# A change to a kernel

A Trainium2 kernel in raw Bass. Each change is traced through the code before it is run; then its result is given, and at the end why.

## The inputs

From the reference program:

~~~python
D_MODEL = 1024
BATCH = 1
SEQ = 1024
DEPTH = 1
GRID_W = 64
HEAD_DIM = 64
D_MIX = D_MODEL
A_HEADS = 8
A_KV_HEADS = 2
B_HEADS = 8
A_WIDTH = A_HEADS * HEAD_DIM
A_KV_WIDTH = A_KV_HEADS * HEAD_DIM
B_WIDTH = B_HEADS * HEAD_DIM
SPLITS = (A_WIDTH, A_KV_WIDTH, A_KV_WIDTH, A_WIDTH, B_WIDTH, B_WIDTH, B_WIDTH, B_WIDTH)
D_IN = sum(SPLITS)
Q_BLOCK = 128
AXIS_DIM = HEAD_DIM // 2
ROPE_PAIRS = AXIS_DIM // 2
ROPE_THETA = 10000.0
NA_KH = 8
NA_KW = 16
NA_COL_BLOCK = 16
NA_BAND = NA_COL_BLOCK + NA_KW
EPS = 1e-6
D_DN = 512
DN_HEADS = 4
DN_HEAD_DIM = 128
CONV_WIDTH = 4
CHUNK = 64
D_ATT = 512
ATT_HEADS = 8
ATT_HEAD_DIM = 64
DILATED_PATTERNS = ((128, 1), (512, 4), (2048, 16))
N_BUCKETS = 32
MAX_DISTANCE = 2048
D_MIX_2 = D_DN + D_ATT
D_IN_2 = 4 * D_DN + 2 * DN_HEADS + 4 * D_ATT
_drawn_inputs = setup_inputs
def setup_inputs(seed=0):
    out = dict(first_inputs(seed))
    for name, value in second_inputs(seed + 1).items():
        if name != "x":
            out[name + "_2"] = value
    return out
def setup_inputs(seed=0):
    import zlib
    import numpy as np
    out = dict(_drawn_inputs(seed))
    spreads = {}
    factors = {'norm_gain': 8.0,
     'q_norm_a': 8.0,
     'k_norm_a': 8.0,
     'na_rpb': 8.0,
     'q_norm_w_2': 8.0,
     'k_norm_w_2': 8.0,
     'rel_bias_2': 3.013}
    for name, (base, spread) in spreads.items():
        noise = np.random.default_rng([zlib.crc32(name.encode()), seed]).standard_normal(out[name].shape)
        drawn = base * np.exp(spread * noise) if base else spread * noise
        out[name] = __import__('jax').numpy.asarray(drawn.astype(out[name].dtype))
    for name, factor in factors.items():
        out[name] = (out[name] * factor).astype(out[name].dtype)
    return out
~~~

## The kernel

This version passes the check below. Parts that the changes do not touch are left out, as marked.

~~~python
from contextlib import ExitStack
import numpy as np
import concourse.bass as bass
from concourse import mybir
F32 = mybir.dt.float32
F32R = mybir.dt.float32r
ACT = mybir.ActivationFunctionType
ALU = mybir.AluOpType
AX = mybir.AxisListType
P = 128
SEQ = 1024
NT = SEQ // P
D = 1024
KT = D // P
HD = 64
# ... lines 16 to 21 left out
GRID_W, ROWS = 64, 16
# ... lines 23 to 30 left out
ATT_HEADS = 8
# ... lines 32 to 37 left out
        self.nc, self.ctx, self.owned, self.side = nc, ctx, [], side
# ... lines 39 to 44 left out
    def sb(self, name, shape, dt=F32):
        return self.ctx.enter_context(self.nc.sbuf_tensor(name, shape, dt, side=self.side))
    def psum(self, name, shape=(P, 8, 512)):
        return self.ctx.enter_context(self.nc.psum_tensor(name, list(shape), F32))
    def sem(self, name):
        self.owned.append(self.nc.alloc_semaphore(name))
        return self.owned[-1]
    def sems(self, name, n):
        return [self.sem(f"{name}{i}") for i in range(n)]
def rows(ap, t, c0=0, c1=None):
# ... lines 55 to 59 left out
class Turner:
    def __init__(self, nc, k, tag, h, ident, hT_hi, hT_lo, ps, banks, h_ready):
        self.nc, self.ident, self.ps, self.banks = nc, ident, ps, banks
# ... lines 63 to 83 left out
    def split_lo(self, dve, t):
        for half in range(2):
            dve.wait_ge(self.hi_ready, 2 * t + half + 1)
            self.nc.vector.tensor_tensor(self.part(t, half, self.hT_lo),
                                         self.ps[:, self.banks[half], :].rearrange("p (k c) -> p k c", k=4),
                                         self.part(t, half, self.hT_hi).bitcast(F32),
                                         ALU.subtract).then_inc(self.lo_ready, 1)
class Norm(Turner):
    def __init__(self, nc, k, tag, x_dram, gain_dram, ident, hT_hi, hT_lo, ps, x_ring, h_ring, gain):
        super().__init__(nc, k, tag, lambda t: h_ring[t % 2], ident, hT_hi, hT_lo, ps, (6, 7), k.sem(tag + "h_ready"))
# ... lines 94 to 137 left out
        self.col0, self.width, self.by, self.chan, self.dst = col0, width, by, chan, dst
        self.spill, self.at, self.silu, self.scale = spill, at, silu, scale
        self.before = before
# ... lines 141 to 143 left out
class Projection:
    RING = 3
    LAG = 3
    def __init__(self, nc, k, tag, w_dram, chunks, hT_hi, hT_lo, ps, norm, more=0, banks=(0, 1, 2, 3, 4, 5)):
        self.norm, self.banks = norm, banks
        self.nc, self.w_dram, self.chunks, self.hi, self.lo, self.ps = nc, w_dram, chunks, hT_hi, hT_lo, ps
# ... lines 150 to 178 left out
    def load_half(self, sp, h):
        ch, kt = self.chunks[0], KT // 2
        src = self.w_dram[h * kt * P:(h + 1) * kt * P, ch.col0:ch.col0 + ch.total].rearrange("(k p) n -> p k n", p=P)
        sp.dma_start(self.raw[:, h * kt:(h + 1) * kt, 0:ch.total], src).then_inc(self.w_loaded if h else self.half_loaded, 16)
    def load_quarter(self, sp, q):
        ch, kt = self.chunks[0], KT // 4
        src = self.w_dram[q * kt * P:(q + 1) * kt * P, ch.col0:ch.col0 + ch.total].rearrange("(k p) n -> p k n", p=P)
        sp.dma_start(self.raw[:, q * kt:(q + 1) * kt, 0:ch.total], src).then_inc(self.w_loaded if q == 3 else self.quarters_loaded, 16)
    def load(self, sp, c):
# ... lines 188 to 190 left out
        src = self.w_dram[:, ch.col0:ch.col0 + ch.total].rearrange("(k p) n -> p k n", p=P)
        sp.dma_start(self.raw[:, :, 0:ch.total], src).then_inc(self.w_loaded, 16)
# ... lines 193 to 198 left out
    def sync(self, sp, also=None):
# ... lines 200 to 209 left out
    def split_hi(self, act, c):
# ... lines 211 to 216 left out
        self.nc.scalar.copy(self.w_hi[:, c % 2, :, 0:w], self.raw[:, :, 0:w]).then_inc(self.w_hi_ready, 1)
    def split_half_hi(self, act, h):
        kt = slice(h * KT // 2, (h + 1) * KT // 2)
        act.wait_ge(self.w_loaded if h else self.half_loaded, 16)
        self.nc.scalar.copy(self.w_hi[:, 0, kt, :], self.raw[:, kt, :]).then_inc(self.w_hi_ready, 1)
    def split_half_lo(self, dve, h):
        kt = slice(h * KT // 2, (h + 1) * KT // 2)
        dve.wait_ge(self.w_hi_ready, h + 1)
        self.nc.vector.tensor_tensor(self.w_lo[:, 0, kt, :], self.raw[:, kt, :], self.w_hi[:, 0, kt, :].bitcast(F32),
                                     ALU.subtract).then_inc(self.w_lo_ready, 1)
    def split_lo(self, eng, ops, c):
        w = self.chunks[c].total
        eng.wait_ge(self.w_hi_ready, c + self.halves)
        ops.tensor_tensor(self.w_lo[:, c % 2, :, 0:w], self.raw[:, :, 0:w],
                                     self.w_hi[:, c % 2, :, 0:w].bitcast(F32), ALU.subtract).then_inc(self.w_lo_ready, 1)
# ... lines 232 to 234 left out
    def multiply(self, pe, c, j, between=None):
# ... lines 236 to 243 left out
        for kt in range(KT):
# ... lines 245 to 247 left out
            if ch.chan:
                tile, half = j // 2, j % 2
                cols, toks = slice(tile * P, (tile + 1) * P), slice(half * 512, half * 512 + 512)
# ... lines 251 to 266 left out
    def empty(self, eng, by, c, j):
        ch, n = self.chunks[c], self.number[c, j]
        eng.wait_ge(self.job_done, n + 1)
        src = self.ps[:, self.bank(n), 0:512 if ch.chan else ch.width]
        if ch.spill is not None:
# ... lines 272 to 274 left out
            dst = self.stage[:, m % self.RING, 0:ch.width]
        else:
            if ch.before is not None:
                ch.before(eng, j)
            dst = ch.dst(j)
# ... lines 280 to 337 left out
class QueryTurns:
    def __init__(self, nc, g, k, ps, bank):
        self.nc, self.g, self.ps, self.bank = nc, g, ps, bank
        self.units = [(t, h) for t in range(NT) for h in range(A_HEADS)]
        self.hi = k.sb("a_q_hi", [P, 2, 4 * P], F32R)
        self.lo = k.sb("a_q_lo", [P, 2, 4 * P], F32R)
        self.twice = k.sb("a_q_twice", [P, 2, 4, 2, HD])
        self.doubled = k.sem("a_q_doubled")
# ... lines 346 to 348 left out
        self.scores_ready = k.sem("a_scores_ready")
    def double(self, pool, grp):
        t, h = self.units[4 * grp]
        if grp >= 2:
            pool.wait_ge(self.transposed, grp - 1)
        src = self.g.qkv_a[:, t, h * HD:(h + 4) * HD].rearrange("p (h d) -> p h d", d=HD)
        self.nc.gpsimd.tensor_copy(self.twice[:, grp % 2, :, :, :],
                                   src.unsqueeze(2).to_broadcast([P, 4, 2, HD])).then_inc(self.doubled, 1)
    def turn(self, pe, grp):
        pe.wait_ge(self.doubled, grp + 1)
# ... lines 359 to 364 left out
    def high(self, act, grp):
        act.wait_ge(self.transposed, grp + 1)
        if grp >= 2:
            act.wait_ge(self.scores_ready, 4 * (grp - 1))
        self.nc.scalar.copy(self.hi[:, grp % 2, :], self.ps[:, self.bank, :]).then_inc(self.hi_ready, 1)
    def low(self, dve, grp):
        dve.wait_ge(self.hi_ready, grp + 1)
        self.nc.vector.tensor_tensor(self.lo[:, grp % 2, :], self.ps[:, self.bank, :], self.hi[:, grp % 2, :].bitcast(F32),
                                     ALU.subtract).then_inc(self.lo_ready, 1)
def project_1_part(nc, g, k, ps, hT_hi, hT_lo, q_turns):
# ... lines 375 to 408 left out
    def sync(sp):
        norm.load(sp, 0)
        norm.load_gain(sp)
        sp.dma_start(g.ident[:, :], g.ident_d).then_inc(g.ident_loaded, 16)
# ... lines 413 to 425 left out
        W = 4 * RIDX * NA_LINE
# ... lines 427 to 431 left out
    def gpsimd(pool):
        pr.gpsimd(pool, 2, KEYS_AT + 1)
        pool.wait_ge(roped, NT)
        for n in range(2 * A_KV):
# ... lines 436 to 438 left out
            src = qkv[:, 4 * half:4 * half + 4, 512 + kv * HD:512 + (kv + 1) * HD]
            nc.gpsimd.tensor_copy(k_twice[:, n % 2, :, :, :],
                                  src.unsqueeze(2).to_broadcast([P, 4, 2, HD])).then_inc(k_doubled, 1)
# ... lines 442 to 472 left out
    def vector(dve):
# ... lines 474 to 520 left out
        for n in range(2 * A_KV):
            kv, half = n // 2, n % 2
            dve.wait_ge(k_transposed, n + 1)
            both = g.kk[:, kv, half * 512:half * 512 + 512]
            step(nc.vector.tensor_copy(both, ps[:, 6 + n % 2, :]))
            lo = g.kk[HD:P, kv, half * 512:half * 512 + 512]
            nc.vector.tensor_tensor(lo, ps[HD:P, 6 + n % 2, :], lo.bitcast(F32), ALU.subtract).then_inc(kk_ready, 1)
# ... lines 528 to 531 left out
    part = Part(sync, gpsimd, tensor, scalar, vector, {"k_transposed": k_transposed, "kk_ready": kk_ready})
    part.projection = pr
    return part
def attention_a_part(nc, g, k, ps, q_turns, before, pt_aside, front):
# ... lines 536 to 539 left out
    q_hi, q_lo = q_turns.hi, q_turns.lo
    v = k.sb("a_v", [P, A_KV, NT, 2, HD], F32R)
    def prob(u):
        return g.tok[:, 4 * (u % 2):4 * (u % 2) + 4, 768:1024]
    pt_hi, pt_lo = ([k.sb(f"a_pt_{n}0", [P, NT, 4 * P], F32R)] + aside for n, aside in (("hi", pt_aside[0::2]), ("lo", pt_aside[1::2])))
# ... lines 545 to 549 left out
    q_lo_ready, scores_ready = q_turns.lo_ready, q_turns.scores_ready
# ... lines 551 to 580 left out
    def split_v(pool, kv):
        v0 = 640 + kv * HD
        src = g.qkv_a[:, :, v0:v0 + HD]
        nc.gpsimd.tensor_copy(v[:, kv, :, 0, :], src).then_inc(v_hi_ready, 1)
        pool.wait_ge(v_hi_ready, kv + 1)
        nc.gpsimd.tensor_tensor(v[:, kv, :, 1, :], src, v[:, kv, :, 0, :].bitcast(F32),
                                ALU.subtract).then_inc(v_lo_ready, 1)
# ... lines 588 to 601 left out
    def tensor(pe):
        def scores(u):
# ... lines 604 to 615 left out
            last.then_inc(scores_ready, 1)
# ... lines 617 to 668 left out
    def vector(dve):
        def row_max(u):
            dve.wait_ge(scores_ready, u + 1)
            s = ps[:, 2 * (u % 2):2 * (u % 2) + 2, :].rearrange("p b n -> p (b n)")
            nc.vector.tensor_reduce(stat[:, 0, u:u + 1], s, AX.X, ALU.max, negate=True).then_inc(max_ready, 1)
        def probs_low(u, half):
            grp, i = u // 4, u % 4
            dve.wait_ge(pt_hi_ready, 2 * u + half + 1)
            nc.vector.tensor_tensor(part(pt_lo, grp, half, i), ps[:, 4 + half, :].rearrange("p (c q) -> p c q", c=4),
                                    part(pt_hi, grp, half, i).bitcast(F32), ALU.subtract).then_inc(pt_lo_ready, 1)
# ... lines 679 to 683 left out
        def add_halves(grp):
# ... lines 685 to 689 left out
            both = ps[:, out_bank(grp), :].rearrange("p (h x d) -> p h d x", x=2, d=HD)
            nc.vector.tensor_reduce(halves_sum[:, grp % 2, :, :], both, AX.X, ALU.add).then_inc(halves_added, 1)
# ... lines 692 to 744 left out
def stage_first(nc, g, near):
    with ExitStack() as ctx:
        k = Kit(nc, ctx)
        ps = k.psum("f_ps")
# ... lines 749 to 763 left out
        def _(sp):
# ... lines 765 to 767 left out
        def _(pool):
# ... lines 769 to 771 left out
        def _(pe):
# ... lines 773 to 775 left out
        def _(act):
# ... lines 777 to 779 left out
        def _(dve):
# ... lines 781 to 783 left out
class NearFront:
    SLOTS = 4
    W = NA_KH * GRID_W
# ... lines 787 to 791 left out
        self.prob = k.sb("b_prob", [P, 2, self.W + 2 * GRID_W])
        self.prob_t = k.sb("b_prob_t", [P, 2, 5 * P])
        self.v = k.sb("b_v", [P, NT, 512])
        self.v_loaded = g.b_v_loaded
    def signals(self, k):
        self.zeroed = k.sem("b_zeroed")
        self.placed = k.sem("b_first_placed")
        self.high_ready = k.sem("b_first_high_ready")
        self.low_ready = k.sem("b_first_low_ready")
    def place(self, pool, u, placed, count):
        p, r = u // ROWS, u % ROWS
        for i in range(2):
            half = slice(i * HD, (i + 1) * HD)
            q = self.g.qbT[half, p, r * GRID_W:(r + 1) * GRID_W]
            hi = self.q_diag[half, u % self.SLOTS, 0, half]
            self.nc.gpsimd.tensor_copy(hi, q).then_inc(placed, 1)
            pool.wait_ge(placed, count + 2 * i + 1)
            self.nc.gpsimd.tensor_tensor(self.q_diag[half, u % self.SLOTS, 1, half], q, hi.bitcast(F32),
                                         ALU.subtract).then_inc(placed, 1)
# ... lines 811 to 824 left out
    def scalar(self, act):
        self.keys_high(0).then_inc(self.high_ready, 1)
    def vector(self, dve):
        dve.wait_ge(self.high_ready, 1)
        self.keys_low(0).then_inc(self.low_ready, 1)
def neighbourhood_part(nc, g, k, ps, w_hi, w_lo, front):
# ... lines 831 to 834 left out
    W = NA_KH * GRID_W
    v, v_loaded = front.v, front.v_loaded
    q_diag, k_hi, k_lo, prob, prob_t = front.q_diag, front.k_hi, front.k_lo, front.prob, front.prob_t
# ... lines 838 to 842 left out
    scores_ready = k.sem("b_scores_ready")
# ... lines 844 to 858 left out
    def send(sp, p, r0, r1):
        sp.wait_ge(out_stored, 2 * (ROWS * p + r1))
        for i in range(2):
            h = 2 * p + i
            dst = g.out_b[:, h * HD:(h + 1) * HD].rearrange("(r c) d -> c r d", c=GRID_W)[:, r0:r1, :]
            sp.dma_start(dst, out[i * HD:(i + 1) * HD, p % 2, r0:r1, :]).then_inc(pair_sent[p % 2], 16)
# ... lines 865 to 873 left out
    def gpsimd(pool):
        for u in range(front.SLOTS, n_units):
            pool.wait_ge(scores_ready, u - front.SLOTS + 1)
            front.place(pool, u, q_placed, 4 * (u - front.SLOTS))
    def tensor(pe, op):
        def scores(u):
# ... lines 880 to 887 left out
            hi, lo = (t[:, p % 2, r0 * GRID_W:r0 * GRID_W + W] for t in (k_hi, k_lo))
            nc.tensor.matmul(ps[:, u % 2, :], q_diag[:, u % 4, 0, :], hi, start=True, stop=False)
            nc.tensor.matmul(ps[:, u % 2, :], q_diag[:, u % 4, 0, :], lo, start=False, stop=False)
            nc.tensor.matmul(ps[:, u % 2, :], q_diag[:, u % 4, 1, :], hi, start=False, stop=True).then_inc(scores_ready, 1)
        def turn_probs(u):
            _, _, tiles, c0 = window(units[u][1])
# ... lines 894 to 905 left out
        def values(u):
            p, r = units[u]
            _, t0, tiles, _ = window(r)
# ... lines 909 to 932 left out
    def vector(dve):
        def bias_and_max(u):
            p, r = units[u]
            first = window(r)[0] - r + NA_KH - 1
            dve.wait_ge(scores_ready, u + 1)
# ... lines 938 to 977 left out
    def scalar(act):
# ... lines 979 to 983 left out
        def empty_first(u):
# ... lines 985 to 987 left out
            nc.scalar.copy(prob_t[:, u % 2, 0:2 * P], ps[:, 2 * (u % 2) + 2, 0:2 * P]).then_inc(pt_first_ready, 1)
        def empty_second(u):
            n = window(units[u][1])[2] - 2
            act.wait_ge(turned_second, u + 1)
            nc.scalar.copy(prob_t[:, u % 2, 2 * P:(2 + n) * P], ps[:, 2 * (u % 2) + 3, 0:n * P]).then_inc(pt_second_by[1], 1)
        def keys_high(p):
            if p >= 2:
                act.wait_ge(scores_ready, ROWS * (p - 1))
# ... lines 996 to 1010 left out
class WeightSplit:
    def __init__(self, nc, k, tag, w_dram, w_hi, w_lo, raw=None, other=None):
        self.nc, self.w_dram, self.hi, self.lo = nc, w_dram, w_hi, w_lo
# ... lines 1014 to 1022 left out
    def split_hi(self, eng, copy, kt):
        eng.wait_ge(self.loaded[kt % 2], 8 * self.counted + 16 * (kt // 2 + 1))
        copy(self.hi[:, kt, :], self.raw[:, kt % 2, :]).then_inc(self.hi_ready, 1)
    def split_lo(self, eng, ops, kt):
        eng.wait_ge(self.hi_ready, self.counted + kt + 1)
        ops.tensor_tensor(self.lo[:, kt, :], self.raw[:, kt % 2, :], self.hi[:, kt, :].bitcast(F32),
                                     ALU.subtract).then_inc(self.lo_ready, 1)
class OutProjection:
    def __init__(self, nc, k, tag, g, ps, w_hi, w_lo, mixed, mixed_ready, hi, lo, other=None):
        self.nc, self.g, self.ps, self.w_hi, self.w_lo = nc, g, ps, w_hi, w_lo
        self.mixed, self.mixed_ready = mixed, mixed_ready
        self.swaps = False
        self.hi, self.lo = hi, lo
# ... lines 1036 to 1041 left out
    def turn(self, pe, t):
        for half in range(2):
# ... lines 1044 to 1047 left out
            for j in range(4):
                c = 4 * half + j
                last = self.nc.tensor.transpose(self.ps[:, n % 4, j * P:(j + 1) * P],
                                                self.mixed[:, t % 2, c * P:(c + 1) * P], self.g.ident[:, :])
            last.then_inc(self.half_turned, 1)
    def multiply(self, pe, t):
        pe.wait_ge(self.lo_ready, self.counted + 2 * t + 2)
        for half in range(2):
# ... lines 1056 to 1058 left out
            cols = slice(half * 512, half * 512 + 512)
            for kt in range(KT):
                hi, lo = self.hi[:, t % 2, kt, :], self.lo[:, t % 2, kt, :]
                for i, (a, b) in enumerate(((hi, self.w_hi), (hi, self.w_lo), (lo, self.w_hi))):
                    last = self.nc.tensor.matmul(self.ps[:, 4 + n % 4, :], a, b[:, kt, cols],
# ... lines 1064 to 1076 left out
    def split_hi(self, act, t):
        for half in range(2):
# ... lines 1079 to 1082 left out
            self.nc.scalar.copy(self.part(self.hi, n), self.turned(n)).then_inc(self.hi_ready, 1)
    def split_lo(self, dve, t):
        for half in range(2):
            n = 2 * t + half
            dve.wait_ge(self.hi_ready, self.counted + n + 1)
            self.nc.vector.tensor_tensor(self.part(self.lo, n), self.turned(n), self.part(self.hi, n).bitcast(F32),
                                         ALU.subtract).then_inc(self.lo_ready, 1)
    def add_half(self, dve, t, half, y, x):
        n = 2 * t + half
        cols = slice(half * 512, half * 512 + 512)
        dve.wait_ge(self.job_done, self.counted + n + 1)
        self.nc.vector.tensor_tensor(y[:, cols], self.ps[:, 4 + n % 4, :], x[:, cols],
# ... lines 1095 to 1098 left out
class BiasLine:
    LINE = SEQ + P
    def __init__(self, k, nc, line_dram, onehot_d, rel_d, ps, banks, onehot_at, line_at):
        self.nc, self.line_dram, self.onehot_d, self.rel_d, self.ps = nc, line_dram, onehot_d, rel_d, ps
        self.banks = banks
        self.onehot = self.piece(onehot_at, 33)
        self.line = self.piece(line_at, ATT_HEADS)
        self.rel = k.sb("bl_rel", [33, ATT_HEADS])
# ... lines 1107 to 1118 left out
    def tensor(self, pe):
        pe.wait_ge(self.loaded, 32)
        for p in range(3):
            if p >= 2:
                pe.wait_ge(self.third_copied, p - 1)
            self.nc.tensor.matmul(self.ps[0:ATT_HEADS, self.banks[p % 2], 0:self.LINE // 3], self.rel[:, :],
                                  self.onehot[:, p, :], start=True, stop=True).then_inc(self.third_ready, 1)
    def vector(self, dve):
        for p in range(3):
            dve.wait_ge(self.third_ready, p + 1)
            self.nc.vector.tensor_copy(self.line[:, p, :],
                                       self.ps[0:ATT_HEADS, self.banks[p % 2], 0:self.LINE // 3]).then_inc(self.third_copied, 1)
class Gates:
# ... lines 1132 to 1148 left out
        self.upper, self.ps, self.bank = upper, ps, bank
# ... lines 1150 to 1184 left out
    def vector(self, dve):
# ... lines 1186 to 1198 left out
        step(nc.vector.tensor_tensor(sc[:, 2], a_in, sc[:, 7, 0, :].unsqueeze(1).to_broadcast([P, NT, DN_HEADS]), ALU.add))
# ... lines 1200 to 1206 left out
        step(nc.vector.tensor_tensor(sc[:, 2], sc[:, 2], sc[:, 6, 0, :].unsqueeze(1).to_broadcast([P, NT, DN_HEADS]), ALU.mult))
# ... lines 1208 to 1216 left out
def project_part(nc, g, k, ps, w_hi, w_lo, gates, near, send):
    att_tok = g.tok
# ... lines 1219 to 1240 left out
    conv_in = k.sb("conv_in", [P, 2, SEQ + 3])
    conv_y = k.sb("conv_y", [P, 2, SEQ])
# ... lines 1243 to 1260 left out
    att = [Chunk(AQ2 + c * CW, CW, "act", dst=lambda t, c=c: att_tok[:, t, c * CW:(c + 1) * CW]) for c in range(4)]
# ... lines 1262 to 1265 left out
    def conv_chunk(i):
# ... lines 1267 to 1272 left out
        def dst(j):
# ... lines 1274 to 1276 left out
        return Chunk(col, CW, "act", chan=True, dst=dst, before=before)
# ... lines 1278 to 1280 left out
    turner = Turner(nc, k, "n2_", lambda t: att_tok[:, t, :], g.ident, w_hi, w_lo, ps, TURN, h_ready)
# ... lines 1282 to 1344 left out
    def gpsimd(pool):
        def mix(t):
            pool.wait_ge(gate_loaded[t % 2], 16 * (t // 2 + 1))
            nc.gpsimd.tensor_tensor(gate[:, t % 2, 0:512], att_tok[:, t, 0:512], gate[:, t % 2, 0:512],
# ... lines 1349 to 1402 left out
    def scalar(act):
# ... lines 1404 to 1413 left out
        def silu(n):
# ... lines 1415 to 1418 left out
            dst = g.vT[:, n, :] if n < 4 else g.kT[:, slots[n] - 4, :] if slots[n] >= 4 else g.qT[:, slots[n], :]
            nc.scalar.activation(dst, conv_y[:, n % 2, :], ACT.Silu).then_inc(silu_done, 1)
            if n >= 4:
                act.wait_ge(silu_done, n + 1)
                nc.scalar.activation(conv_y[:, n % 2, :], dst, ACT.Square).then_inc(squared, 1)
# ... lines 1424 to 1469 left out
    def vector(dve):
# ... lines 1471 to 1480 left out
        def scale(t, i):
# ... lines 1482 to 1487 left out
            dst, by, ready = (yt, final_gain, y_ready) if i == 0 else (att_tok[:, t, :], gain2, h_ready)
            nc.vector.scalar_tensor_tensor(dst, yt, stat[:, i, 3, t:t + 1], by, ALU.mult, ALU.mult).then_inc(ready, 1)
# ... lines 1490 to 1497 left out
        last = NT - 1
# ... lines 1499 to 1513 left out
        for t in range(NT):
            dve.wait_ge(pr.emptied["act"], 3 * NT + t + 1)
            x = att_tok[:, t, :]
# ... lines 1517 to 1522 left out
        q_rstd = head_stat[:, 1, :].rearrange("p (t h) -> p t h", h=16)[:, :, 0:ATT_HEADS]
        step(nc.vector.tensor_scalar(q_rstd, q_rstd, HD ** -0.5, None, ALU.mult))
        dve.wait_ge(consts_loaded, 32)
        for t in range(NT):
            x = att_tok[:, t, :].rearrange("p (h d) -> p h d", d=HD)
            step(nc.vector.tensor_tensor(x, x, head_stat[:, 1, t * 16:(t + 1) * 16].unsqueeze(2).to_broadcast([P, 16, HD]),
                                         ALU.mult))
            x4 = att_tok[:, t, :].rearrange("p (w h d) -> p w h d", w=2, d=HD)
            nc.vector.tensor_tensor(x4, x4, gain[:, :, :].unsqueeze(2).to_broadcast([P, 2, 8, HD]),
# ... lines 1532 to 1534 left out
        for n in range(12):
# ... lines 1536 to 1544 left out
            step(nc.vector.tensor_scalar(acc, conv_in[:, n % 2, 3:3 + SEQ], conv_w[:, s, 3:4], None, ALU.mult))
            for i in (2, 1, 0):
                taps = nc.vector.scalar_tensor_tensor(acc, conv_in[:, n % 2, i:i + SEQ], conv_w[:, s, i:i + 1], acc,
# ... lines 1548 to 1563 left out
def delta_part(nc, g, k, ps, gates, projection):
# ... lines 1565 to 1578 left out
    S = k.sb("d_S", [P, H4, P])
# ... lines 1580 to 1687 left out
    def tensor(pe, following):
        class front:
            @staticmethod
            def keys(t):
# ... lines 1692 to 1696 left out
                for h in range(H4):
                    last = nc.tensor.transpose(bank(1)[:, h, :], g.kT[:, h, t * P:(t + 1) * P], g.ident[:, :])
                last.then_inc(s["kt_ready"], 1)
            @staticmethod
            def values(t):
                if t >= 3:
                    pe.wait_ge(s["S_ready"], 2 * (t - 2))
                for h in range(H4):
                    last = nc.tensor.transpose(bank(2)[:, h, :], g.vT[:, h, t * P:(t + 1) * P], g.ident[:, :])
# ... lines 1706 to 1719 left out
            def khat_turn(t):
                pe.wait_ge(s["khat_ready"], t + 1)
                for h in range(H4):
                    last = nc.tensor.transpose(bank(1)[:, h, :], khat[:, h, :], g.ident[:, :])
# ... lines 1724 to 1836 left out
    def vector(dve, following):
        class front:
            @staticmethod
            def ends(t):
# ... lines 1841 to 1843 left out
                nc.vector.tensor_tensor(tl[:, :], gch[:, t % 2, :, CHUNK - 1], gc[:, t, :], ALU.subtract).then_inc(s["ends_ready"], 1)
            @staticmethod
            def keys(t):
# ... lines 1847 to 1852 left out
                nc.vector.tensor_tensor(khat[:, :, :], bank(1), rk.unsqueeze(2).to_broadcast([P, H4, P]),
                                        ALU.mult).then_inc(s["khat_ready"], 1)
            @staticmethod
            def values(t):
# ... lines 1857 to 1859 left out
                nc.vector.tensor_tensor(vb[:, t % 2, :, :], bank(2), beta[:, t, :].unsqueeze(2).to_broadcast([P, H4, P]),
# ... lines 1861 to 1881 left out
            def attn(t):
                dve.wait_ge(s["level_masked"], LEVELS * t + 1)
                nc.vector.tensor_tensor(T[:, t % 2, :, :], levels[:, LEVELS + 1, :].unsqueeze(1).to_broadcast([P, H4, CHUNK]),
                                        Al[:, t % 2, 0, :, :], ALU.subtract).then_inc(s["T0_ready"], 1)
# ... lines 1886 to 1894 left out
        class inv:
# ... lines 1896 to 1899 left out
            def update(t, l):
                m = (LEVELS - 1) * t + l - 1
                dve.wait_ge(s["dX_ready"], m + 1)
                nc.vector.tensor_tensor(X[:, t % 2, :, :], X[:, t % 2, :, :], own(4), ALU.subtract).then_inc(s["X_ready"], 1)
# ... lines 1904 to 1912 left out
        class rec:
            @staticmethod
            def read(t, c):
# ... lines 1916 to 1921 left out
                nc.vector.tensor_tensor(vnew[r, :, :], u[r, t % 2, :, :], bank(6 + c)[r, :, :], ALU.subtract).then_inc(s["vnew_ready"], 1)
# ... lines 1923 to 1950 left out
    def scalar(act, following):
        class front:
# ... lines 1953 to 1976 left out
            def khat_turn(t):
# ... lines 1978 to 1980 left out
                nc.scalar.copy(khatT[:, :, :], bank(1)).then_inc(s["khatT_ready"], 1)
# ... lines 1982 to 2003 left out
        class inv:
            @staticmethod
            def z(t, l):
# ... lines 2007 to 2010 left out
                nc.scalar.copy(Z[:, :, :], own(3)).then_inc(s["Z_copied"], 1)
# ... lines 2012 to 2020 left out
            def apply_u(t):
# ... lines 2022 to 2024 left out
                nc.scalar.copy(u[:, t % 2, :, :], bank(1)).then_inc(s["u_copied"], 1)
            @staticmethod
            def apply_w(t):
# ... lines 2028 to 2031 left out
                nc.scalar.copy(w_cols, ps[:, 5:8:2, 0:H4 * CHUNK].rearrange("p c (h j) -> p h c j", h=H4)).then_inc(s["w_copied"], 1)
        class rec:
            @staticmethod
            def read(t, c):
# ... lines 2036 to 2040 left out
                nc.scalar.copy(oq[other, :, :], bank(6 + c)[other, :, :]).then_inc(s["oq_ready"], 1)
# ... lines 2042 to 2053 left out
    def gpsimd(pool, following):
        def over_heads(m):
            return m.unsqueeze(1).to_broadcast([P, H4, CHUNK])
        def per_row(col, width=P):
            return col.unsqueeze(2).to_broadcast([P, H4, width])
# ... lines 2059 to 2158 left out
    part = Part(sync, gpsimd, tensor, scalar, vector, s)
    part.sync_rest = sync_rest
    return part
ORDER = (7, 0, 6, 1, 5, 2, 4, 3)
def causal_part(nc, g, k, ps, w_hi, w_lo, delta):
    units = [(h, i) for h in range(ATT_HEADS) for i in ORDER]
# ... lines 2165 to 2177 stand in the diff
    low_ready = k.sem("c_low_ready")
    scores_ready = k.sem("c_scores_ready")
    max_ready = k.sem("c_max_ready")
    prob_ready = k.sem("c_prob_ready")
    pt_by = {"act": k.sem("c_pt_by_act"), "dve": k.sem("c_pt_by_dve")}
    out_ready = k.sem("c_out_ready")
    recip_ready = k.sem("c_recip_ready")
    out_stored = k.sem("c_out_stored")
    def blocks(u):
        return units[u][1] + 1
# ... lines 2188 to 2201 stand in the diff
        return sum(emptier(*job) == by for job in turns[:turn_number[u, piece] + 1])
    def wait_emptied(eng, u, piece):
        by = emptier(u, piece)
# ... lines 2205 to 2212 stand in the diff
                sp.wait_ge(max_ready, NT * (h - 1))
            band = bass.AP(tensor=g.line.tensor, offset=h * BiasLine.LINE, ap=[[1, P], [1, SEQ]])
            sp.dma_start(table[:, h % 2, :], band).then_inc(table_loaded[h % 2], 16)
        load_table(0)
        sp.wait_ge(delta.s["kt_ready"], NT)
        sp.dma_start(v[:, :, :], g.v_att.rearrange("(t p) c -> p t c", p=P)).then_inc(v_loaded, 16)
        sp.wait_ge(delta.s["o_summed"], NT)
        load_table(1)
        ws.load(sp, 0)
        ws.load(sp, 1)
        for h in range(2, ATT_HEADS):
# ... lines 2224 to 2275 stand in the diff
            for piece, (first, end) in enumerate(pieces(u)):
                n = turn_number[u, piece]
                if n >= 2:
                    wait_emptied(pe, *turns[n - 2])
                for j in range(first, end):
                    last = nc.tensor.transpose(ps[:, 4 + n % 2, (j - first) * P:(j - first + 1) * P],
                                               prob[:, u % 3, j * P:(j + 1) * P], g.ident[:, :])
                last.then_inc(turned, 1)
        def values(u):
# ... lines 2285 to 2291 left out
            for j in range(blocks(u)):
                for q in range(2):
                    last = nc.tensor.matmul(ps[q * HD:(q + 1) * HD, 6 + u % 2, 0:HD],
                                            prob_t[:, u % 3, j * P + q * HD:j * P + (q + 1) * HD],
                                            v[:, j, h * HD:(h + 1) * HD], start=(j == 0), stop=(j == blocks(u) - 1))
            last.then_inc(out_ready, 1)
        for _ in range(4):
            yield
# ... lines 2300 to 2303 left out
        for part in range(4):
            turn_prep(0, part)
            yield
        scores(0)
        scores(1)
        for u in range(n_units):
            if u + 2 < n_units:
                scores(u + 2)
# ... lines 2312 to 2319 stand in the diff
        values(n_units - 2)
        pe.wait_ge(max_ready, n_units)
        out.turn(pe, 0)
# ... lines 2323 to 2337 stand in the diff
            dve.wait_ge(scores_ready, u + 1)
            if u % NT == 0:
                dve.wait_ge(table_loaded[h % 2], 16 * (h // 2 + 1))
            if u >= 3:
                dve.wait_ge(turned, turns_through(u - 3))
            s = ps[:, score_bank(u):score_bank(u) + 2, :].rearrange("p b n -> p (b n)")[:, 0:width]
            nc.vector.tensor_tensor_reduce(prob[:, u % 3, 0:width], s, table[:, h % 2, width - 1::-1],
                                           -1.0, -NEG, ALU.add, ALU.min, stat[:, 0, u:u + 1]).then_inc(max_ready, 1)
        def empty(u):
            for piece, (first, end) in enumerate(pieces(u)):
                n = turn_number[u, piece]
                if emptier(u, piece) == "dve":
# ... lines 2350 to 2352 left out
                    nc.vector.tensor_copy(prob_t[:, u % 3, first * P:end * P],
                                          ps[:, 4 + n % 2, 0:(end - first) * P]).then_inc(pt_by["dve"], 1)
        def store(u):
# ... lines 2356 to 2360 left out
            nc.vector.tensor_scalar(g.att_tok[:, i, h * HD:(h + 1) * HD], ps[:, 6 + u % 2, 0:HD], stat[:, 2, u:u + 1],
                                    None, ALU.mult).then_inc(out_stored, 1)
        for _ in range(4):
            yield
        for part in range(4):
            low(0, part)
            yield
# ... lines 2368 to 2370 left out
        yield
        out.factors(dve)
        for u in range(n_units):
# ... lines 2374 to 2376 left out
                out.mix(dve, 0)
            if u == n_units - 1:
                out.mix(dve, 1)
            if u >= 3:
                store(u - 3)
# ... lines 2382 to 2399 stand in the diff
            nc.scalar.activation(s, s, ACT.Exp, bias=stat[:, 0, u:u + 1], scale=-1.0,
                                 accum_out=stat[:, 1, u:u + 1]).then_inc(prob_ready, 1)
        def empty(u):
            for piece, (first, end) in enumerate(pieces(u)):
                n = turn_number[u, piece]
                if emptier(u, piece) == "act":
# ... lines 2406 to 2408 left out
                    nc.scalar.copy(prob_t[:, u % 3, first * P:end * P],
                                   ps[:, 4 + n % 2, 0:(end - first) * P]).then_inc(pt_by["act"], 1)
        for _ in range(4):
            yield
        for part in range(4):
            high(0, part)
            yield
        exponentials(0)
        exponentials(1)
        for u in range(n_units):
# ... lines 2419 to 2426 stand in the diff
    return Part(sync, gpsimd, tensor, scalar, vector, {"max_ready": max_ready, "out_ready": out_ready, "weights_low": ws.lo_ready,
                                                          "out_stored": out_stored})
class First:
    def __init__(self, op, gate_loaded, b_loaded, x_loaded, weights):
        self.op, self.gate_loaded, self.b_loaded, self.x_loaded, self.weights = op, gate_loaded, b_loaded, x_loaded, weights
class Out2:
    pass
def out_2_part(nc, g, k, ps, w_hi, w_lo, causal, first):
    N = ATT_HEADS * NT
    gate = g.c_raw[:, 0, :].rearrange("p (n c) -> p n c", n=2)
    z = g.c_raw[:, 1, :].rearrange("p (n c) -> p n c", n=2)
    x, y, mixed = g.c_prob_t, g.c_prob, g.c_table
    mT_hi, mT_lo = (t[:, :, :].rearrange("p a (k c) -> p a k c", k=KT) for t in (g.c_q_hi, g.c_q_lo))
# ... lines 2440 to 2489 left out
    def gpsimd(pool):
# ... lines 2491 to 2498 left out
        for t in range(NT):
# ... lines 2500 to 2502 left out
            src = g.vT[:, :, t * P:(t + 1) * P]
            if t >= 2:
                pool.wait_ge(op.half_turned, op.counted + 2 * (t - 1))
            step(nc.gpsimd.tensor_tensor(m, src, fac[:, 3, t, :].unsqueeze(2).to_broadcast([P, DN_HEADS, DK]), ALU.mult))
            step(nc.gpsimd.tensor_tensor(m, m, norm_w[:, :].unsqueeze(1).to_broadcast([P, DN_HEADS, DK]), ALU.mult))
# ... lines 2508 to 2541 left out
    def mix(dve, t):
        if t >= 2:
            dve.wait_ge(op.half_turned, op.counted + 2 * (t - 1))
        dve.wait_ge(causal.s["out_stored"], N - NT + ORDER.index(t) + 1)
        dve.wait_ge(gate_loaded[t % 2], LOADED + 16 * (t // 2 + 1))
        nc.vector.tensor_tensor(mixed[:, t % 2, 512:D], g.att_tok[:, t, 0:512], gate[:, t % 2, :],
# ... lines 2548 to 2563 left out
def stage_second(nc, g, w_hi, w_lo, out_weights, near_ctx, front):
    with ExitStack() as ctx:
        k = Kit(nc, ctx)
        ps = k.psum("s_ps")
# ... lines 2568 to 2572 left out
        values = Kit(nc, ctx, clears=False, side="right")
        g.vT = values.sb("vT", [P, 4, SEQ])
        heads_ctx = ctx.enter_context(ExitStack())
        heads = Kit(nc, heads_ctx, clears=False, side="right")
        with ExitStack() as turned:
            t = Kit(nc, turned, clears=False, side="right")
            g.mT_hi = t.sb("o1_mT_hi", [P, 2, KT, P], F32R)
            g.mT_lo = t.sb("o1_mT_lo", [P, 2, KT, P], F32R)
        g.kT = heads.sb("kT", [P, 4, SEQ])
        g.qT = heads.sb("qT", [P, 4, SEQ])
        with ExitStack() as early_ctx:
            early = Kit(nc, early_ctx, clears=False)
            gates = g.gates
            project, projection = project_part(nc, g, early, ps, w_hi, w_lo, gates, near, send)
            k.owned += early.owned
        out_weights.close()
        heads_ctx.close()
        with ExitStack() as delta_ctx:
# ... lines 2591 to 2596 stand in the diff
        w_hi = k.sb("w_out2_hi", [P, KT, D], F32R)
        w_lo = k.sb("w_out2_lo", [P, KT, D], F32R)
        g.c_prob = k.sb("c_prob", [P, 3, SEQ])
        g.c_prob_t = k.sb("c_prob_t", [P, 3, SEQ])
        g.c_stat = k.sb("c_stat", [P, 3, ATT_HEADS * NT])
        g.o2_norm_w = k.sb("o2_norm_w", [P, DK])
        g.o2_fac = k.sb("o2_fac", [P, 4, NT, DN_HEADS])
        k.sb("c_margin", [P, 512])
        g.osq = k.sb("d_osq", [P, DN_HEADS, P])
# ... lines 2606 to 2612 stand in the diff
        out = out_2_part(nc, g, k, ps, w_hi, w_lo, causal, projection.first)
        block = ctx.enter_context(nc.Block())
        @block.sync
        def _(sp):
            near.sync(sp)
            project.sync(sp, delta)
# ... lines 2619 to 2622 left out
        def _(pool):
# ... lines 2624 to 2627 left out
            for _ in rest:
# ... lines 2629 to 2631 left out
        def _(pe):
# ... lines 2633 to 2636 left out
            for _ in rest:
# ... lines 2638 to 2640 left out
        def _(act):
# ... lines 2642 to 2645 left out
            for _ in rest:
# ... lines 2647 to 2649 left out
        def _(dve):
# ... lines 2651 to 2654 left out
            for _ in rest:
# ... lines 2656 to 2672 left out
    same = i // CHUNK == j // CHUNK
# ... lines 2674 to 2679 left out
def second_inputs(f, everywhere):
    rel = np.ones((33, ATT_HEADS), np.float32)
# ... lines 2682 to 2688 left out
def second_arrays(nc, g):
# ... lines 2690 to 2696 left out
    g.v_att, g.gate2, g.z = (scratch("s_" + n, (SEQ, 512)) for n in ("v_att", "gate2", "z"))
    g.line = scratch("s_line", (ATT_HEADS, BiasLine.LINE))
# ... lines 2699 to 2701 left out
def build(nc, g):
    def scratch(name, shape):
        return nc.dram_tensor(name, list(shape), F32, kind=g.scratch_kind).ap()
    g.gate1 = scratch("s_gate1", (SEQ, D))
    g.vb = scratch("s_vb", (SEQ, 512))
    g.out_b = scratch("s_out_b", (SEQ, 512))
    g.x1 = scratch("s_x1", (SEQ, D))
    with ExitStack() as top:
        whole = Kit(nc, top, clears=False)
        g.ident = whole.sb("ident", [P, P])
# ... lines 2712 to 2718 left out
        g.att_tok = g.tok
# ... lines 2720 to 2723 left out
        first = Kit(nc, near_ctx, clears=False, side="right")
        g.na_table = first.sb("na_table", [P, 4 * RIDX, GRID_W])
        g.qbT = first.sb("qbT", [P, 4, SEQ])
        g.kbT = first.sb("kbT", [P, 4, SEQ])
        g.kk = first.sb("kk", [P, A_KV, SEQ], F32R)
# ... lines 2729 to 2731 left out
        both = Kit(nc, out_weights, clears=False)
        w_hi = both.sb("w_out_hi", [P, KT, D], F32R)
        w_lo = both.sb("w_out_lo", [P, KT, D], F32R)
        stage_second(nc, g, w_hi, w_lo, out_weights, near_ctx, front)
def shape_constants():
    t = np.arange(SEQ)
# ... lines 2738 to 2759 left out
    at = GRID_W - NA_KW
# ... lines 2761 to 2767 left out
def kernel(**inputs):
# ... lines 2769 to 2774 left out
    g.out = nc.dram_tensor("out", [SEQ, D], F32, kind="ExternalOutput").ap()
    build(nc, g)
    r = run_bass_kernel_spmd(nc, [arrays], core_ids=[0])
    return r.results[0]["out"].reshape(1, SEQ, D)
# ... lines 2779 to 2790 left out
~~~

## The check

Each version is built for the chip and then run in the instruction-level simulator with its race detector on. The run must end, and the outputs must be finite and agree with the reference within bounds. A version can fail by a data race, a semaphore race, a deadlock, NaN or inf, wrong values, a read of memory that it has not written, or a refusal by the build. The simulator fills memory that was never written with NaN and refuses most reads of bytes that still belong to an earlier tile. The race detector takes semaphore waits and drains, with what follows from them, as order. Queue order serves between TensorE's matmuls and transposes, except in the row-tile case below; on another engine it does not order a compute instruction's write after an earlier compute instruction's read, whatever the distance. It also counts as data races, when nothing orders them, two engines on one PSUM bank and 32-partition quadrant, reads included; two matmuls from different row tiles of one tiling mode into one bank and quadrant; and two Pool instructions in which different Q7 cores both read or both write the same 16 partitions, the cores being counted from each operand's start partition. A wait on an engine's compute instruction covers its earlier compute instructions. Most reads of SBUF or PSUM bytes last written under another tensor's name are refused, padding included.

## Change 1, to the kernel above

~~~diff
--- before.py
+++ after.py
@@ -2165,13 +2165,14 @@
     n_units = len(units)
     PREP_AT = (0, 1, 3, 4)
     PREP_BANK = 3
-    v, table, kk, q_hi, q_lo = g.c_v, g.c_table, g.c_kk, g.c_q_hi, g.c_q_lo
-    prob, prob_t, twice = g.c_prob, g.c_prob_t, g.c_twice
+    v, table = g.c_v, g.c_table
+    kk, q_hi, q_lo = ([both[:, 0, :], both[:, 1, :], g.c_third[:, n, :]] for n, both in enumerate((g.c_kk, g.c_q_hi, g.c_q_lo)))
+    prob, prob_t = g.c_prob, g.c_prob_t
     ws = WeightSplit(nc, k, "c_w_", g.w_out2, w_hi, w_lo, g.c_raw, delta.weights)
     stat = g.c_stat
     table_loaded = k.sems("c_table_loaded", 2)
     v_loaded = k.sem("c_v_loaded")
-    doubled = k.sem("c_doubled")
+    q_doubled = k.sem("c_q_doubled")
     prep_turned = k.sem("c_prep_turned")
     turned = k.sem("c_turned")
     high_ready = k.sem("c_high_ready")
@@ -2188,14 +2189,14 @@
     def pieces(u):
         return [(j, min(j + 4, blocks(u))) for j in range(0, blocks(u), 4)]
     def preps(u):
-        h = u // NT + 1
-        return [(h, PREP_AT.index(u % NT))] if u % NT in PREP_AT and h < ATT_HEADS else []
+        h = u // NT
+        return [((h + 1) // 2, PREP_AT.index(u % NT))] if u % NT in PREP_AT and h % 2 and h + 1 < ATT_HEADS else []
     turns = [(u, piece) for u in range(n_units) for piece in range(len(pieces(u)))]
     turn_number = {job: n for n, job in enumerate(turns)}
     def score_bank(u):
         return 2 * (u % 2)
-    def prep_bank(h, part):
-        return part + 1 if h == 0 else PREP_BANK
+    def prep_bank(pair, part):
+        return part + 1 if pair == 0 else PREP_BANK
     def emptier(u, piece):
         return "dve" if piece == 1 or u % 4 == 3 else "act"
     def pieces_emptied(u, piece, by):
@@ -2205,8 +2206,8 @@
         eng.wait_ge(pt_by[by], pieces_emptied(u, piece, by))
     def turns_through(u):
         return turn_number[u, len(pieces(u)) - 1] + 1
-    def half_of(t, h, part):
-        return t[:, h % 2, (part % 2) * 512:(part % 2) * 512 + 512]
+    def half_of(t, h, part, side):
+        return t[h % 3][side * HD:(side + 1) * HD, (part % 2) * 512:(part % 2) * 512 + 512]
     def sync(sp):
         def load_table(h):
             if h >= 2:
@@ -2224,52 +2225,47 @@
             ws.load(sp, h)
             load_table(h)
     def gpsimd(pool):
-        def double(h, part):
-            m = 4 * h + part
-            if m >= 2:
-                pool.wait_ge(prep_turned, m - 1)
-            c0 = (512 if part < 2 else 0) + h * HD
-            src = g.att_tok[:, 4 * (part % 2):4 * (part % 2) + 4, c0:c0 + HD]
-            nc.gpsimd.tensor_copy(twice[:, m % 2, :, :, :],
-                                  src.unsqueeze(2).to_broadcast([P, 4, 2, HD])).then_inc(doubled, 1)
+        def double(pair, part):
+            pool.wait_ge(low_ready, 8 * pair + 2 * part + 2)
+            for side in range(2):
+                for m in (q_hi, q_lo):
+                    last = nc.gpsimd.tensor_copy(half_of(m, 2 * pair + side, part, 1 - side), half_of(m, 2 * pair + side, part, side))
+            last.then_inc(q_doubled, 1)
+        for _ in range(5):
+            yield
         double(0, 0)
         yield
         double(0, 1)
         yield
-        for _ in range(3):
-            yield
-        double(0, 2)
-        yield
-        double(0, 3)
-        yield
         yield
         pool.wait_ge(delta.s["o_ready"], NT)
         for h in range(ATT_HEADS):
-            if h + 1 < ATT_HEADS:
-                for part in range(4):
-                    double(h + 1, part)
+            if h % 2 and h + 1 < ATT_HEADS:
+                for part in range(2):
+                    double((h + 1) // 2, part)
             ws.split_hi(pool, nc.gpsimd.tensor_copy, h)
             ws.split_lo(pool, nc.gpsimd, h)
     def tensor(pe, out):
-        def turn_prep(h, part):
-            pe.wait_ge(doubled, 4 * h + part + 1)
-            if h >= 1:
-                pe.wait_ge(low_ready, 4 * h + part)
+        def turn_prep(pair, part):
+            if pair >= 1:
+                pe.wait_ge(low_ready, 8 * pair + 2 * part)
+            c0 = (0 if part < 2 else 512) + pair * P
             for j in range(4):
-                src = twice[:, part % 2, j, :, :].rearrange("p a d -> p (a d)")
-                last = nc.tensor.transpose(ps[:, prep_bank(h, part), j * P:(j + 1) * P], src, g.ident[:, :])
+                last = nc.tensor.transpose(ps[:, prep_bank(pair, part), j * P:(j + 1) * P],
+                                           g.att_tok[:, 4 * (part % 2) + j, c0:c0 + P], g.ident[:, :])
             last.then_inc(prep_turned, 1)
         def scores(u):
             h, i = units[u]
-            pe.wait_ge(low_ready, 4 * h + 4)
+            pe.wait_ge(low_ready, 8 * (h // 2) + 8)
+            pe.wait_ge(q_doubled, 2 * (h // 2) + 2)
             if u >= 2:
                 pe.wait_ge(max_ready, u - 1)
             q = slice(i * P, (i + 1) * P)
             for half in range((blocks(u) + 3) // 4):
                 cols = slice(512 * half, min(512 * half + 512, P * blocks(u)))
                 bank = ps[:, score_bank(u) + half, 0:cols.stop - cols.start]
-                nc.tensor.matmul(bank, q_hi[:, h % 2, q], kk[:, h % 2, cols], start=True, stop=False)
-                last = nc.tensor.matmul(bank, q_lo[:, h % 2, q], kk[:, h % 2, cols], start=False, stop=True)
+                nc.tensor.matmul(bank, q_hi[h % 3][:, q], kk[h % 3][:, cols], start=True, stop=False)
+                last = nc.tensor.matmul(bank, q_lo[h % 3][:, q], kk[h % 3][:, cols], start=False, stop=True)
             last.then_inc(scores_ready, 1)
         def turn_probs(u):
             pe.wait_ge(prob_ready, u + 1)
@@ -2312,8 +2308,8 @@
             if u == 0:
                 pe.wait_ge(delta.s["o_ready"], NT)
             turn_probs(u)
-            for h, part in preps(u):
-                turn_prep(h, part)
+            for pair, part in preps(u):
+                turn_prep(pair, part)
             if u >= 2 and u % 2 == 0:
                 values(u - 2)
                 values(u - 1)
@@ -2323,15 +2319,17 @@
         values(n_units - 1)
         yield
     def vector(dve, out):
-        def low(h, part):
-            bank = prep_bank(h, part)
-            dve.wait_ge(high_ready, 4 * h + part + 1)
-            if part < 2:
-                dst = half_of(kk, h, part)[HD:P, :]
-                nc.vector.tensor_tensor(dst, ps[HD:P, bank, :], dst.bitcast(F32), ALU.subtract).then_inc(low_ready, 1)
-            else:
-                nc.vector.tensor_tensor(half_of(q_lo, h, part), ps[:, bank, :], half_of(q_hi, h, part).bitcast(F32),
-                                        ALU.subtract).then_inc(low_ready, 1)
+        def low(pair, part):
+            bank = prep_bank(pair, part)
+            for side in range(2):
+                dve.wait_ge(high_ready, 8 * pair + 2 * part + side + 1)
+                turned_side = ps[side * HD:(side + 1) * HD, bank, :]
+                h = 2 * pair + side
+                if part < 2:
+                    hi, dst = half_of(q_hi, h, part, side), half_of(q_lo, h, part, side)
+                else:
+                    hi, dst = half_of(kk, h, part, side), half_of(kk, h, part, 1 - side)
+                nc.vector.tensor_tensor(dst, turned_side, hi.bitcast(F32), ALU.subtract).then_inc(low_ready, 1)
         def bias_and_max(u):
             h, i = units[u]
             width = P * blocks(u)
@@ -2382,18 +2380,19 @@
             if u + 2 < n_units:
                 bias_and_max(u + 2)
             empty(u)
-            for h, part in preps(u):
-                low(h, part)
+            for pair, part in preps(u):
+                low(pair, part)
         for u in range(n_units - 3, n_units):
             store(u)
         yield
     def scalar(act, out):
-        def high(h, part):
-            act.wait_ge(prep_turned, 4 * h + part + 1)
-            if h >= 2:
-                act.wait_ge(scores_ready, NT * (h - 1))
-            dst = half_of(kk if part < 2 else q_hi, h, part)
-            nc.scalar.copy(dst, ps[:, prep_bank(h, part), :]).then_inc(high_ready, 1)
+        def high(pair, part):
+            act.wait_ge(prep_turned, 4 * pair + part + 1)
+            if pair >= 1:
+                act.wait_ge(scores_ready, NT * (2 * pair - 1))
+            for side in range(2):
+                dst = half_of(q_hi if part < 2 else kk, 2 * pair + side, part, side)
+                nc.scalar.copy(dst, ps[side * HD:(side + 1) * HD, prep_bank(pair, part), :]).then_inc(high_ready, 1)
         def exponentials(u):
             act.wait_ge(max_ready, u + 1)
             s = prob[:, u % 3, 0:P * blocks(u)]
@@ -2419,8 +2418,8 @@
             if u == 4:
                 out.root(act)
             empty(u)
-            for h, part in preps(u):
-                high(h, part)
+            for pair, part in preps(u):
+                high(pair, part)
             if u + 2 < n_units:
                 exponentials(u + 2)
         yield
@@ -2591,6 +2590,7 @@
             early = Kit(nc, delta_ctx, clears=False)
             shared = Kit(nc, ctx, clears=False, side="right")
             g.c_v = shared.sb("c_v", [P, NT, 512])
+            g.c_third = shared.sb("c_third", [P, 3, SEQ], F32R)
             delta = delta_part(nc, g, early, ps, gates, projection)
             delta.weights = near.weights
             k.owned += early.owned
@@ -2606,7 +2606,7 @@
         g.c_kk = k.sb("c_kk", [P, 2, SEQ], F32R)
         g.c_q_hi = k.sb("c_q_hi", [P, 2, SEQ], F32R)
         g.c_q_lo = k.sb("c_q_lo", [P, 2, SEQ], F32R)
-        g.c_twice = k.sb("c_twice", [P, 2, 4, 2, HD])
+        k.sb("c_room", [P, SEQ])
         g.c_table = k.sb("c_table", [P, 2, SEQ])
         g.c_raw = k.sb("c_raw", [P, 2, SEQ])
         causal = causal_part(nc, g, k, ps, w_hi, w_lo, delta)
~~~

### Trace

1. The hunks in order.
- Setup: `kk`, `q_hi`, `q_lo` become lists of three slots, the third being `g.c_third[:, n, :]`; `twice` goes; `doubled` becomes `q_doubled`.
- `preps`, `prep_bank`: preparation per head pair, on odd heads; banks 1 to 4 for pair 0, bank 3 later.
- `half_of`: slot `h % 3`, partitions 0:64 or 64:128.
- `gpsimd`: `double` copies `q_hi`, `q_lo` across partition halves; yields are moved.
- `tensor`: `turn_prep` transposes `g.att_tok` directly; `scores` waits on `low_ready` and `q_doubled`.
- `low`, `high`: two instructions per part; parts 0, 1 are queries, parts 2, 3 keys.
- Allocation: `c_third` of [P, 3, SEQ] on the right side; `c_room` replaces `c_twice`.

2. Semaphore counts. `prep_turned` gains 1 per part, `high_ready` and `low_ready` gain 2, `q_doubled` gains 1 for parts 0 and 1.
- Pair 0, part 0: `high` waits `prep_turned` 1, `low` waits `high_ready` 1 then 2, `double(0, 0)` waits `low_ready` 2.
- Pair 1, part 2: `turn_prep` waits `low_ready` 8 + 4 = 12, which is the end of part 1 on bank 3.
- Pair 3: `scores` waits `low_ready` 32 and `q_doubled` 8, both the final totals.
- Each semaphore has one incrementing engine, so no wait has two ways to be met.

3. Can the waits form a cycle? Pair 1 is prepared at u = 8, 9, 11, 12. `high(1, part)` waits `scores_ready` 8, and the loop has issued `scores(u + 2)` = `scores(10)` by then. `scores(16)` is issued at u = 14 and needs `q_doubled` 4. Pool reaches `double(1, 0)` after `split_lo(0)`, whose load precedes the loop on the sync queue. For pair 2, Pool first needs `split_hi(2)`, loaded before `load_table(2)` with its wait on `max_ready` 8. For pair 3, `split_hi(4)` follows `load_table(3)`, which needs `max_ready` 16, long before u = 40. No cycle forms among the printed lines.

4. Values. For head 2p, side 0: `kk` rows 0:64 hold the high part and rows 64:128 the low part. For side 1 the halves swap. The queries are duplicated on both halves, so the contraction gives q·k_hi + q·k_lo in both cases. Columns `pair * P` and `512 + pair * P` cover two heads of 64. The arithmetic agrees with the old form.

5. Slot reuse. Pair 1 writes head 2 into slot 2 and head 3 into slot 0, last read by head 0, units 0 to 7. `act.wait_ge(scores_ready, NT * (2 * pair - 1))` is 8 and covers them. Pair 3 writes slots 0 and 1 (heads 3 and 4, units up to 39) and waits for 40, while head 5 runs on slot 2. `low` and `double` follow `high` through `high_ready` and `low_ready`. `out_2_part` still reuses `g.c_q_hi` and `g.c_q_lo` under the same names. The write-after-read is closed.

6. PSUM banks in `high` and `low`. After `high_ready` 1, VectorE reads `ps[0:64, bank]` while ScalarE may still read `ps[64:128, bank]`. The Trainium skill, "PSUM — Partial Sum Buffer", states that two engines on different quadrants of one bank run clean. These are quadrants 0, 1 against 2, 3. The next transpose into bank 3 waits for both `low` instructions. No conflict arises here.

7. Operands of `low`. Both `turned_side` and `hi` start at `side * HD`; only one input is in SBUF and one in PSUM. For keys the output starts at the other half. The hang and refusal rules concern two SBUF inputs, which do not occur. On an output of 64 partitions that starts 64 away from the inputs, the Trainium skill does not say, so this stays open as a possible refusal.

8. The reads of `g.att_tok` by TensorE. The old `double` read them on Pool, and `pe.wait_ge(doubled, ...)` is removed. For pair 0 `turn_prep` now holds no wait. The lines before `for part in range(4): turn_prep(0, part)` are left out, as are the waits of `delta_part`, so the order against the VectorE scaling and the earlier users of banks 1 to 4 cannot be read off. Against `store`, which writes columns `h * HD`: heads 2p and 2p+1 are stored after their scores, which follow the turns. Pair 1 reads columns 128:256 while heads 0 and 1 write 0:128.

9. The copies of `double(0, 0)`, after `low_ready` 2, in issue order:
- A: `q_hi` slot 0, reads partitions 0:64, writes 64:128, columns 0:512.
- B: `q_lo` slot 0, the same partitions.
- C: `q_hi` slot 1, reads 64:128, writes 0:64.
- D: `q_lo` slot 1, the same as C, with `then_inc(q_doubled, 1)`.

No two of these touch the same bytes. The check counts two Pool instructions in which different Q7 cores both read, or both write, the same 16 partitions, with cores counted from each operand's start partition. Within `double`, core 0 reads 0:16 in A and B and 64:80 in C and D; it writes 64:80 in A and B and 0:16 in C and D. Reads against reads and writes against writes show no pair of different cores.

10. The Pool neighbours of `double`. Are there unordered Pool instructions over all 128 partitions? In the loop at h = 1, `double(1, 0)` and `double(1, 1)` are followed by `ws.split_hi(pool, nc.gpsimd.tensor_copy, 1)`: `copy(self.hi[:, kt, :], self.raw[:, kt % 2, :])`. There partitions 64:80 are read and written by core 4. In C and D core 0 reads 64:80, and in A and B core 0 writes 64:80. Different cores therefore read, and write, the same 16 partitions.

11. Does a wait order them? `split_hi(1)` waits only on `self.loaded[1]`, a DMA issued by `ws.load(sp, 1)` before the sync loop, which does not follow from `double(1, 1)`. Pool never waits on `q_doubled`. The Trainium skill, "GPSIMD Engine Reference", states that consecutive Pool instructions are no barrier between cores. On the other side, `split_lo(0)` precedes `double(1, 0)`, and the wait on `low_ready` 10 does not pass through `ws.lo_ready` in any printed line. For pair 0 the neighbours are in `delta_part.gpsimd`, which is left out, and `split_hi(0)`, behind `o_ready`. The pair at h = 1 is unordered on every schedule, and it recurs at h = 3 and h = 5. The old `double` started every operand at partition 0 and had no such pair.

12. Space. `c_room` is 1024 × 4 = 4096 bytes, equal to `c_twice` at 2 × 4 × 2 × 64 × 4 = 4096. `c_third` adds 3 × 1024 × 4 = 12288 bytes per partition. It may lie over the closed `kT`, `qT` region; its first writer is `high(1, 0)`, far behind `o_ready`, and all of a slot is written before `scores` reads it. The total cannot be formed from the printed lines.

13. Weighing. Counts, slots, banks and values close. A refusal for space or for the shifted partitions is possible but does not follow from a printed line. The cross-half Pool copies beside `split_hi` and `split_lo` meet the detector's rule on Q7 cores with no wait between them, whatever the schedule. The forecast is a data race on the Pool engine, at `double(1, part)` at the latest.

Verdict before the run: it fails with a data race (chance of passing: 24 in 100).

### Result

The version failed with a data race.

~~~text
RaceCondition: Serialization hazard (Pool instruction with Q7 core 4 writing SBUF partitions 64-79 then Pool instruction with Q7 core 0 writing SBUF partitions 64-79): the earlier instruction is Pool instruction #456 and engine Pool is only synchronized with Pool instructions through #454 when the current instruction issues; two Q7 cores both reading, or both writing, the same 16 SBUF partitions at the same time can corrupt data and hang the Pool engine (seen on trn2 hardware). Make the Pool engine wait for the earlier instruction's completion before it issues the current one.
Earlier instruction:
I-7151 :  PL TensorTensor wait:S[d_o_summed]>=6 out=[dt.float32@d_osq_set:[[512, 128], [1, 512]]] in=[dt.float32@vT_set+768:[[4096, 128], [1024, 4], [1, 128]], dt.float32@vT_set+768:[[4096, 128], [1024, 4], [1, 128]]] op=AluOpType.mult  update:S[d_osq_ready]++1
Current instruction:
I-7153 :  PL TensorCopy wait:S[c_low_ready]>=2 out=[dt.float32r@c_q_hi_set+131072:[[2048, 64], [1, 512]]] in=[dt.float32r@c_q_hi_set:[[2048, 64], [1, 512]]] 
~~~

## Trying a fix

Steps 10 and 11 found it. At pair 0, `d_osq` instruction #456 writes partitions 64-79 with core 4; `double(0, 0)`, waiting only on `c_low_ready`, writes them with core 0. Pool is synchronized through #454. Every `double` needs Pool completion before and after its copies, including beside `ws.split_hi`.

~~~diff
--- before.py
+++ after.py
@@ -2228,8 +2228,12 @@
         def double(pair, part):
             pool.wait_ge(low_ready, 8 * pair + 2 * part + 2)
+            n = 4 * pair + 2 * part
+            nc.gpsimd.memset(g.c_room[0:16, 0:1], 0.0).then_inc(q_doubled, 1)
+            pool.wait_ge(q_doubled, n + 1)
             for side in range(2):
                 for m in (q_hi, q_lo):
                     last = nc.gpsimd.tensor_copy(half_of(m, 2 * pair + side, part, 1 - side), half_of(m, 2 * pair + side, part, side))
             last.then_inc(q_doubled, 1)
+            pool.wait_ge(q_doubled, n + 2)
         for _ in range(5):
             yield
@@ -2258,5 +2262,5 @@
             h, i = units[u]
             pe.wait_ge(low_ready, 8 * (h // 2) + 8)
-            pe.wait_ge(q_doubled, 2 * (h // 2) + 2)
+            pe.wait_ge(q_doubled, 4 * (h // 2) + 4)
             if u >= 2:
                 pe.wait_ge(max_ready, u - 1)
@@ -2607,5 +2611,5 @@
         g.c_q_hi = k.sb("c_q_hi", [P, 2, SEQ], F32R)
         g.c_q_lo = k.sb("c_q_lo", [P, 2, SEQ], F32R)
-        k.sb("c_room", [P, SEQ])
+        g.c_room = k.sb("c_room", [P, SEQ])
         g.c_table = k.sb("c_table", [P, 2, SEQ])
         g.c_raw = k.sb("c_raw", [P, 2, SEQ])
~~~

The memset touches partitions 0-15 only, which core 0 always serves, so it adds no core pair. Waiting for it covers all earlier Pool work; the second wait covers the four copies before later full-width work. Each pair now adds four to `q_doubled`, matching `scores`. No semaphore or space is added. The risks are an ownership conflict on `c_room` and a second race in the left-out parts, such as the unguarded `turn_prep(0, part)`; passing is more likely. Chance of passing: 77 in 100.

The patched version passed the check.

The pass confirms that the memset and the two waits order the `double` copies against their full-width Pool neighbours; the patched version was not run on a chip. It cures the fault and keeps the change. "Every `double` needs Pool completion before and after its copies" is too wide: in the loop the two parts follow directly with the same cores. The overlap there is given up. No wait was tested alone.

## Why change 1 failed

The deciding rule stands in the check: two Pool instructions must be ordered if different Q7 cores both read, or both write, the same 16 partitions, with cores counted from each operand's start partition. In the kernel before the change, the copy into `twice` spanned 128 partitions from 0, so a partition had the same core there as in its full-width neighbours. The message says that such a pair can corrupt data and hang the Pool engine on trn2.

The trace in hindsight. Steps 9 to 11 decided it, and their core assignment holds: copy A against a full-width Pool neighbour with no wait between that covers the neighbour's completion. The trace named `split_hi` at h = 1. The run stopped earlier, at pair 0, whose neighbour step 11 had placed in left-out lines. The failing run did not reach the h = 1 pair; the patched version orders it as well.

Steps 7, 8 and 12 rested on open rules or left-out lines. The build accepted the shifted output of `low` and the 12288 bytes of `c_third`. The pass of the patched version shows that the detector finds `turn_prep` of pair 0 ordered; none of this settles the chip.

To carry over. When a change adds or moves a Pool instruction, and its operand or a neighbour's starts at a partition other than 0, list the core that serves each 16 partitions and compare it with the Pool instructions before and after, interleaved parts included. Each pair with different cores on the same partitions, both reading or both writing, must be ordered by a wait that covers the earlier one's completion, directly or through what other waits imply, or by a drain.
